# A change to a kernel

A Trainium2 kernel in raw Bass. Each change is traced through the code before it is run; then its result is given, and at the end why.

## The inputs

From the reference program:

~~~python
D_MODEL = 1024
BATCH = 1
SEQ = 512
DEPTH = 2
N_A_LAYERS = DEPTH // 2
N_B_LAYERS = DEPTH - N_A_LAYERS
EPS = 1e-6
A_HEADS = 8
A_DK = 128
A_DV = 256
A_QK_W = A_HEADS * A_DK
A_V_W = A_HEADS * A_DV
A_CONV_CH = 2 * A_QK_W + A_V_W
A_IN_W = A_CONV_CH + A_V_W + 2 * A_HEADS
CONV_W = 4
CHUNK = 64
B_Q_HEADS = 32
B_KV_HEADS = 4
B_GROUP = B_Q_HEADS // B_KV_HEADS
B_HD = 64
B_W = B_Q_HEADS * B_HD
B_KV_W = B_KV_HEADS * B_HD
WINDOW = 128
BLOCK = 128
N_BUCKETS = 32
MAX_DIST = 128
N_MIXERS = 2
POOL_WINDOWS = (2, 4, 8, 16)
N_POOL_GROUPS = len(POOL_WINDOWS)
POOL_GROUP_DIM = D_MODEL // N_POOL_GROUPS
CONV_KERNEL = 31
D_FF = ((8 * D_MODEL // 3 + 255) // 256) * 256
RMS_EPS = 1e-6
LN_EPS = 1e-5
FFN_RESIDUAL_WEIGHT = 0.5
N_POOL_LAYERS = len(range(0, DEPTH, N_MIXERS))
N_CONV_LAYERS = len(range(1, DEPTH, N_MIXERS))
_drawn_inputs = setup_inputs
def setup_inputs(seed=0):
    out = dict(first_inputs(seed))
    for name, value in second_inputs(seed + 1).items():
        if name != "x":
            out[name + "_2"] = value
    return out
def setup_inputs(seed=0):
    import zlib
    import numpy as np
    out = dict(_drawn_inputs(seed))
    spreads = {}
    factors = {'a_norm': 2.756,
     'a_o_gain': 4.891,
     'kv_norm': 8.0,
     'k_gain': 8.0,
     'b_norm': 8.0,
     'b_q_gain': 8.0,
     'b_sinks': 64.0,
     'pool_b_2': 200.0,
     'conv_b_pw1_2': 200.0,
     'conv_b_dw_2': 200.0,
     'conv_ln_b_2': 200.0,
     'conv_b_pw2_2': 200.0,
     'norm_g_2': 8.0,
     'ffn_w_in_2': 4.272,
     'ffn_w_out_2': 4.262,
     'pool_w_2': 2.956,
     'pool_scale_2': 32.184,
     'conv_w_pw1_2': 35.339,
     'conv_w_dw_2': 35.662,
     'conv_ln_g_2': 64.0,
     'conv_w_pw2_2': 26.998}
    for name, (base, spread) in spreads.items():
        noise = np.random.default_rng([zlib.crc32(name.encode()), seed]).standard_normal(out[name].shape)
        drawn = base * np.exp(spread * noise) if base else spread * noise
        out[name] = __import__('jax').numpy.asarray(drawn.astype(out[name].dtype))
    for name, factor in factors.items():
        out[name] = (out[name] * factor).astype(out[name].dtype)
    return out
~~~

## The kernel

This version passes the check below. Parts that the changes do not touch are left out, as marked.

~~~python
import math
from contextlib import ExitStack
import numpy as np
import concourse.bass as bass
from concourse import mybir
F32 = mybir.dt.float32
F32R = mybir.dt.float32r
ACT = mybir.ActivationFunctionType
ALU = mybir.AluOpType
P = 128
D = 1024
T = 512
KC = D // P
TC = T // P
A_HEADS, A_DK, A_DV, TAPS = 8, 128, 256, 4
A_QK_W, A_V_W = A_HEADS * A_DK, A_HEADS * A_DV
A_Z0 = 2 * A_QK_W + A_V_W
A_AB0 = A_Z0 + A_V_W
A_PAIRS = A_HEADS // 2
B_HEADS, B_KV, B_HD = 32, 4, 64
B_W, B_KV_W = B_HEADS * B_HD, B_KV * B_HD
WINDOW = 128
BUCKETS, MAX_DIST = 32, 128
FF = 2816
# ... lines 25 to 31 stand in the diff
TILE = 2048
MASKED = -1e30
EPS, LN_EPS = 1e-6, 1e-5
A_BODY = "IIIIIIOO"
A_TILES = "IIII" + A_BODY * (A_PAIRS - 1) + "IIOO"
B_STEPS = B_HEADS // 4
B_TILES = "II" + "IIO" * (B_STEPS - 1) + "O"
FF_TILES = "II" + "IIO" * (FF_STEPS - 1) + "O"
TILES = A_TILES + "II" + B_TILES
# ... lines 41 to 50 left out
T_PW1 = len(TILES)
TILES += "I" * 8
T_PW2 = len(TILES)
# ... lines 54 to 57 left out
CHUNK_CREDIT, SPLIT_CREDIT, IN_CREDIT, OUT_CREDIT = 1, 2, 4, 8
def chunks_before(t):
    return sum(CHUNKS[k] for k in TILES[:t])
def in_before(t):
    return 2 * TILES[:t].count("I")
# ... lines 63 to 66 left out
def at(f, t, i, period):
    return f(t) if i is None else i * (f(t + period) - f(t)) + f(t)
class Marks:
    def __init__(self, sem, names):
        self.sem, self.names = sem, names
        self.n, self.pos, self.next = len(names), {x: k for k, x in enumerate(names)}, 0
# ... lines 73 to 83 left out
    def before(self, eng, name, i=0):
# ... lines 85 to 93 left out
PARAMS = {}
# ... lines 95 to 100 left out
        PARAMS[name] = row
# ... lines 102 to 105 left out
        PARAMS[name] = row
        row += n
_place()
def build(nc, x, a_norm, a_w_in, a_conv, a_A_log, a_dt_bias, a_o_gain, a_w_out, kv_norm, w_kv,
# ... lines 110 to 113 left out
    with ctx:
        def sb(name, shape, dt=F32, into=ctx):
            return into.enter_context(nc.sbuf_tensor(name, shape, dt))
        def sem(name):
            return ctx.enter_context(nc.semaphore(name))
# ... lines 119 to 126 left out
        cols = sb("cols", [P, 5 * P])
        ident = sb("ident", [P, P])
        ones = sb("ones", [P, P])
# ... lines 130 to 134 left out
        block_mask = sb("block_mask", [P, LEVELS + 1, BK])
        eps = sb("eps", [P, 4])
# ... lines 137 to 147 left out
        with ExitStack() as s:
            n_sq = sb("n_sq", [P, 2, T], into=s)
            n_sum = sb("n_sum", [P, T], into=s)
            n_rb = sb("n_rb", [P, T], into=s)
            n_rstd = sb("n_rstd", [P, T], into=s)
            n_h = sb("n_h", [P, 2, T], into=s)
        with ExitStack() as s:
            sb("below_setup", [P, NORM_COLS], into=s)
            param_rows = sb("param_rows", [P, 5, P], into=s)
            x_tok = sb("x_tok", [P, TC, D], into=s)
# ... lines 158 to 179 left out
        binv_T, binv = b_wide[:, 0, 0:8 * BK], b_wide[:, 0, 8 * BK:16 * BK]
        bprod = b_wide[:, 1, 0:8 * BK]
        hinv, hprod = masked[:, 0, 0:16 * BK], masked[:, 1, 0:16 * BK]
# ... lines 183 to 205 left out
            f_hid = sb("f_hid", [P, 2, T], into=s)
            pool_g = sb("pool_g", [P, 4, TC, 256], into=s)
            pool_bs = sb("pool_bs", [P, KC], into=s)
            sb("above_b", [P, B_COLS - 4 * T - 4 * TC * 256 - KC], into=s)
            band = sb("band", [P, 4, TC, P + 2 * POOL_PAD], into=s)
        with ExitStack() as s:
            sb("below_d", [P, NORM_COLS], into=s)
# ... lines 213 to 224 stand in the diff
        rel_scratch = nc.dram_tensor("rel_scratch", [B_HEADS, 3 * P], F32, kind="Internal").ap()
        rel_band = bass.AP(tensor=rel_scratch.tensor, offset=0, ap=[[3 * P, B_HEADS], [1, P], [1, 2 * P]])
        gate_scratch = nc.dram_tensor("gate_scratch", [2, A_HEADS, T], F32, kind="Internal").ap()
        gate_rows = [bass.AP(tensor=gate_scratch.tensor, offset=u * A_HEADS * T, ap=[[T, A_HEADS], [0, P], [1, T]])
                     for u in range(2)]
        ps = ctx.enter_context(nc.psum_tensor("ps", [P, 8, T], F32))
        raw_loaded = [sem("raw_loaded0"), sem("raw_loaded1")]
# ... lines 232 to 234 left out
        in_free = sem("in_free")
# ... lines 236 to 239 left out
        sq_ready, sum_ready, stat_ready = sem("sq_ready"), sem("sum_ready"), sem("stat_ready")
        root_ready, inv_ready, wide_ready, bcast_ready, rstd_ready = (
            sem("root_ready"), sem("inv_ready"), sem("wide_ready"), sem("bcast_ready"), sem("rstd_ready"))
        hf_ready, h_hi_ready, h_ready = sem("hf_ready"), sem("h_hi_ready"), sem("h_ready")
        x_loaded, rows_clear, rows_loaded, small_loaded = (
            sem("x_loaded"), sem("rows_clear"), sem("rows_loaded"), sem("small_loaded"))
        cols_ready, x_ready = sem("cols_ready"), sem("x_ready")
        setup_pe, rel_ready, rel_stored = sem("setup_pe"), sem("rel_ready"), sem("rel_stored")
        rel_chain = sem("rel_chain")
        gate_stored, gate_loaded = sem("gate_stored"), sem("gate_loaded")
        SMALL = 16 * 5
# ... lines 251 to 259 stand in the diff
        out_stored, y_ready, y_pe = sem("out_stored"), sem("y_ready"), sem("y_pe")
        def col(name, k):
            c = PARAMS[name] + k
            return cols[:, c:c + 1]
        def cols256(w, c):
            return w[:, c].rearrange("(k p) n -> p k n", p=P)
        def rows256(w, r):
            return w[r, :].rearrange("(k p) n -> p k n", p=P)
        def load(sp, t, src, i=None, period=0):
            sp.wait_ge(lo_done, at(lambda u: u - 2 + SPLIT_CREDIT + 1, t, i, period))
            n = 1024 if len(src.shape) == 3 and src.shape[1] == 2 else 256
            dst = w_raw[:, t % 2].rearrange("p (k n) -> p k n", n=n)
            sp.dma_start(dst, src).then_inc(raw_loaded[t % 2], 16)
        def round_tile(act, t, i=None, period=0):
            act.wait_ge(raw_loaded[t % 2], at(lambda u: 16 * (u // 2 + 1), t, i, period))
            if t >= 2 or i is not None:
                act.wait_ge(chunk_done, at(lambda u: chunks_before(u - 1) + CHUNK_CREDIT, t, i, period))
            nc.scalar.activation(w_hi[:, t % 2], w_raw[:, t % 2], ACT.Copy).then_inc(hi_done, 1)
        def split_tile(dve, t, i=None, period=0):
            dve.wait_ge(hi_done, at(lambda u: u + 1, t, i, period))
            nc.vector.tensor_tensor(w_lo[:, t % 2], w_raw[:, t % 2], w_hi[:, t % 2].bitcast(F32),
                                    ALU.subtract).then_inc(lo_done, 1)
        def arriving(pe, h_from, wh, wl, banks):
            for k in range(KC):
                pe.wait_ge(h_ready, h_from + k + 1)
                for c in range(2):
                    w, dst = slice(k * 256 + c * P, k * 256 + c * P + P), ps[:, banks[c]]
                    nc.tensor.matmul(dst, wh[:, w], h_hi[:, k], start=k == 0, stop=False)
                    nc.tensor.matmul(dst, wh[:, w], h_lo[:, k], start=False, stop=False)
                    ins = nc.tensor.matmul(dst, wl[:, w], h_hi[:, k], start=False, stop=k == KC - 1)
                    if k == KC - 1:
                        ins.then_inc(chunk_done, 1)
        def products(dst, terms):
            for k, (wh, wl, xh, xl) in enumerate(terms):
                last = k == len(terms) - 1
                nc.tensor.matmul(dst, wh, xh, start=(k == 0), stop=False)
                nc.tensor.matmul(dst, wh, xl, start=False, stop=False)
                m = nc.tensor.matmul(dst, wl, xh, start=False, stop=last)
            return m
        def pe_tile(pe, t, i=None, period=0, h_from=None, all_free=False, between=None):
            kind, slot = TILES[t], t % 2
            pe.wait_ge(lo_done, at(lambda u: u + 1 + SPLIT_CREDIT, t, i, period))
            wh, wl = w_hi[:, slot], w_lo[:, slot]
            if kind == "I":
                bank = 2 * ((in_before(t) // 2) % 2)
                pe.wait_ge(in_free, at(in_before, t, i, period) + (IN_CREDIT if all_free else IN_CREDIT - 2))
                if h_from is not None:
                    arriving(pe, h_from, wh, wl, (bank, bank + 1))
                    return
                for c in range(2):
                    terms = []
                    for k in range(KC):
                        w = slice(k * 256 + c * P, k * 256 + c * P + P)
                        terms.append((wh[:, w], wl[:, w], h_hi[:, k], h_lo[:, k]))
                    products(ps[:, bank + c], terms).then_inc(chunk_done, 1)
                    if c == 0 and between is not None:
                        between()
            else:
                pe.wait_ge(pair_ready, at(lambda u: pairs_before(u) + 1, t, i, period))
                buf = pairs_before(t) % 2
                for n in range(8):
                    pe.wait_ge(out_free, at(out_before, t, i, period) + (n - 4 + OUT_CREDIT + 1))
                    terms = []
                    for k in range(2):
                        w = slice(k * D + n * P, k * D + n * P + P)
                        terms.append((wh[:, w], wl[:, w], a_hi[:, buf, k], a_lo[:, buf, k]))
                    products(ps[:, 4 + n % 4], terms).then_inc(chunk_done, 1)
        def add_chunks(dve, t, ns, i=None, period=0, scale=1.0, bias=None, stat=None):
            for n in ns:
                dve.wait_ge(chunk_done, at(chunks_before, t, i, period) + (n + 1 + CHUNK_CREDIT))
                src = ps[:, 4 + n % 4]
                if bias is not None:
                    ins = nc.vector.scalar_tensor_tensor(xT[:, n], src, col(bias, n), xT[:, n], ALU.add, ALU.add)
                else:
                    ins = nc.vector.scalar_tensor_tensor(xT[:, n], src, scale, xT[:, n], ALU.mult, ALU.add)
                ins.then_inc(out_free, 1)
                if stat is not None and n >= 2:
                    dve_sum(dve, stat, n - 1)
        def wait_chunk(eng, t, c, i=None, period=0):
            eng.wait_ge(chunk_done, at(chunks_before, t, i, period) + (c + 1 + CHUNK_CREDIT))
        def out_added(eng, t, n):
            eng.wait_ge(out_free, out_before(t) + n + 1 + OUT_CREDIT)
        def in_all_free(eng, t, i=None, period=0):
            eng.wait_ge(in_free, at(in_before, t, i, period) + IN_CREDIT)
        def out_all_free(eng, t, i=None, period=0):
            eng.wait_ge(out_free, at(out_before, t, i, period) + OUT_CREDIT)
        def act_squares(act, m, ready, src=None):
            for n in range(KC):
                ready(act, n)
                if n >= 2:
                    act.wait_ge(sum_ready, 7 * m + n - 1)
                elif m and n == 1:
                    act.wait_ge(stat_ready, m)
                elif m:
                    act.wait_ge(sum_ready, 7 * m)
                nc.scalar.activation(n_sq[:, n % 2], (xT if src is None else src)[:, n], ACT.Square).then_inc(sq_ready, 1)
        def pe_sums(pe, m, t, bank=6):
            out_all_free(pe, t)
            pe.wait_ge(total_ready, m + 1 if m < LN_STAT else m)
            for c in range(TC):
                ins = nc.tensor.matmul(ps[:, bank, c:c + 1], n_sum[:, c * P:c * P + P], ones[:, 0:1], start=True, stop=True)
            ins.then_inc(stat_ready, 1)
        def pe_stat(pe, m, t):
            pe_sums(pe, m, t)
            pe_spread(pe, m)
        def pe_spread(pe, m):
            pe.wait_ge(wide_ready, SPREAD.index(m) + 1)
            for c in range(TC):
                ins = nc.tensor.matmul(ps[:, 7, c * P:c * P + P], n_rb[:, c * P:c * P + P], ident[:],
                                       start=True, stop=True)
            ins.then_inc(bcast_ready, 1)
        def act_root(act, m, e=0, bank=6):
# ... lines 372 to 378 stand in the diff
            dve.wait_ge(sq_ready, 8 * m + n + 1)
            if n > 1:
                dve.wait_ge(sum_ready, 7 * m + n)
# ... lines 382 to 394 stand in the diff
        def dve_copied(dve, m):
            dve.wait_ge(bcast_ready, SPREAD.index(m) + 1)
# ... lines 397 to 406 stand in the diff
            if meanwhile is not None:
                meanwhile(dve)
            if copied:
                dve_copied(dve, m)
            else:
                dve.wait_ge(bcast_ready, SPREAD.index(m) + 1)
        def dve_h(dve, m, q, gain, prev_tile=None):
            rstd = n_rstd[:] if m in COPIED else ps[:, 7]
            if prev_tile is not None:
                wait_chunk(dve, prev_tile, 1)
            for n in range(KC + 1):
# ... lines 418 to 422 left out
                if n >= 1:
                    dve.wait_ge(h_hi_ready, 8 * q + n)
                    nc.vector.tensor_tensor(h_lo[:, n - 1], n_h[:, (n - 1) % 2],
                                            h_hi[:, n - 1].bitcast(F32), ALU.subtract).then_inc(h_ready, 1)
        def act_h(act, q, after={}):
            for n in range(KC):
                act.wait_ge(hf_ready, 8 * SCALED.index(q) + n + 1)
                nc.scalar.activation(h_hi[:, n], n_h[:, n % 2], ACT.Copy).then_inc(h_hi_ready, 1)
                if n in after:
                    after[n]()
        def act_gained(act, m, q, t, gain, last=None):
            for n in range(KC):
                out_added(act, t, n)
                nc.scalar.activation(h_hi[:, n], xT[:, n], ACT.Copy, scale=col(*gain(n))).then_inc(h_hi_ready, 1)
                if n == KC - 1 and last is not None:
                    round_tile(act, last)
                if n >= 2:
                    act.wait_ge(sum_ready, 7 * m + n - 1)
                else:
                    act.wait_ge(stat_ready, m)
                nc.scalar.activation(n_sq[:, n % 2], xT[:, n], ACT.Square).then_inc(sq_ready, 1)
        def dve_gained(dve, q, gain, add):
            for n in range(KC + 1):
                if n < KC:
                    add(n)
                if n >= 1:
                    dve.wait_ge(h_hi_ready, 8 * q + n)
                    nc.vector.scalar_tensor_tensor(h_lo[:, n - 1], xT[:, n - 1], col(*gain(n - 1)),
                                                   h_hi[:, n - 1].bitcast(F32), ALU.mult, ALU.subtract
                                                   ).then_inc(h_ready, 1)
        def gp_sums(pool, m):
            pool.wait_ge(stat_ready, m)
            for n in range(1, KC):
                pool.wait_ge(sq_ready, 8 * m + n + 1)
                if n > 1:
                    pool.wait_ge(sum_ready, 7 * m + n)
                ins = nc.gpsimd.tensor_tensor(n_sum[:], n_sq[:, 0] if n == 1 else n_sum[:], n_sq[:, n % 2], ALU.add)
                if n < KC - 1:
                    ins.then_inc(sum_ready, 2 if n == 1 else 1)
                else:
                    ins.then_inc(total_ready, 1)
        NA = len(A_BODY)
        heads = (0, 1)
        lv = range(1, LEVELS)
        ROWS = [slice(BK * n, BK * n + BK) for n in range(4)]
# ... lines 468 to 597 left out
        def pe_filler(pe, tiles, i=None, period=0, h_from=None):
            def parts():
                for u in tiles:
                    pe.wait_ge(lo_done, at(lambda w: w + 1 + SPLIT_CREDIT, u, i, period))
                    wh, wl = w_hi[:, u % 2], w_lo[:, u % 2]
                    if h_from is not None and u == tiles[0]:
                        pe.wait_ge(in_free, in_before(u) + IN_CREDIT)
# ... lines 605 to 608 left out
                    for c in range(2):
                        pe.wait_ge(in_free, at(in_before, u, i, period) + (c - 1 + IN_CREDIT))
                        for k in range(KC):
                            w, dst = slice(k * 256 + c * P, k * 256 + c * P + P), ps[:, c]
# ... lines 613 to 760 left out
        def act_take_q(act, c, i):
# ... lines 762 to 770 left out
            nc.scalar.activation(conv_in[:, c % 2, TAPS - 1:], ps[:, c % 2], ACT.Copy).then_inc(in_free, 1)
# ... lines 772 to 796 left out
        def act_a(act, i):
            fn = nc.scalar.activation
            last = last_pair(i)
            def take_z(c):
                t, r, period = a_tile_at(c // 2, i)
                wait_chunk(act, t, c % 2, r, period)
                fn(z_gate[:, c], ps[:, c % 2], ACT.Copy).then_inc(in_free, 1)
# ... lines 804 to 815 left out
            for c in (2, 3, 0, 1):
                a_pe.wait(act, f"ss{c}", i)
                e, scale = (1, 1.0 / A_DK) if c < 2 else (2, 1.0 / 64)
# ... lines 819 to 825 left out
            for a in heads:
                a_gp.wait(act, f"msk{a}", i)
                for c in range(TC):
                    ins = fn(decay[:, a, c * P:c * P + P], masked[:, a, c * P:c * P + P], ACT.Exp,
                             bias=gate["neg_cum"][:, c, bass.ds(i * 2 + a, 1)])
# ... lines 831 to 880 left out
            for a in heads:
                for d in range(2):
                    a_dve.wait(act, f"gt{a}{d}", i)
                    fn(a_hi[:, a, d], z_gate[:, 2 * a + d], ACT.Copy).then_inc(a_hi_ready, 1)
# ... lines 885 to 895 left out
        def dve_pair(dve, t, src, i=None, period=0):
            buf = pairs_before(t) % 2
            for d in range(2):
                dve.wait_ge(a_hi_ready, at(lambda u: 2 * pairs_before(u), t, i, period) + (d + 1))
                ins = nc.vector.tensor_tensor(a_lo[:, buf, d], src[:, d], a_hi[:, buf, d].bitcast(F32), ALU.subtract)
            ins.then_inc(pair_ready, 1)
        def dve_tap(dve, c, j, i, n=None):
            v = nc.vector
            if j == 0:
# ... lines 905 to 908 left out
                dve.wait_ge(in_free, at(in_before, t, r, period) + (2 + IN_CREDIT))
            w = (0, 8)[c == 2] if c < 4 else 16 + c - 4
            step = 2 if c < 4 else 4
            for u in range(2):
                src = conv_in[:, u, j:j + T]
                row = PARAMS["a_conv"] + j * 32 + w + u
                tap = cols[:, row:row + 1] if n is not None else cols[:, bass.ds(i * step + (row + step), 1)]
                dst = qkv[:, c + u]
# ... lines 917 to 939 left out
        def dve_a(dve, i):
# ... lines 941 to 954 left out
            for c in (2, 3, 0, 1):
                a_act.wait(dve, f"rs{c}", i)
                dst = qn[:, c] if c < 2 else qkv[:, c]
# ... lines 958 to 1129 left out
        def act_kv(act):
            fn = nc.scalar.activation
            round_tile(act, T_KV + 1)
            for c in range(4):
                wait_chunk(act, T_KV + c // 2, c % 2)
                fn(kvf[:, c], ps[:, c], ACT.Copy).then_inc(in_free, 1)
                if c < 2:
                    act.wait_ge(in_free, in_before(T_KV) + c + 1 + IN_CREDIT)
# ... lines 1138 to 1201 left out
        def pe_b(pe, j, pp):
# ... lines 1203 to 1206 left out
            def scores(b):
# ... lines 1208 to 1213 left out
                else:
                    b_dve.wait(pe, f"add{b - 1}{pp}", j)
# ... lines 1216 to 1272 left out
        def act_q_take(act, c, t, i, j, pp):
            wait_chunk(act, t, c, i, NB)
            q_act.done(f"sq{c}{pp}", nc.scalar.activation(q_sq[:, c], ps[:, c], ACT.Square))
            nc.scalar.activation(q_cur[:, 1 - pp, c], ps[:, c], ACT.Copy).then_inc(in_free, 1)
        def act_z_take(act, c, t, i, pp):
            wait_chunk(act, t, c, i, NB)
            nc.scalar.activation(zb_gate[:, 1 - pp, c], ps[:, c], ACT.Silu).then_inc(in_free, 1)
# ... lines 1280 to 1286 left out
        def act_b(act, j, pp):
# ... lines 1288 to 1324 left out
            for c in range(2):
                b_dve.wait(act, f"gt{c}{pp}", j)
                fn(a_hi[:, pp, c], zb_gate[:, pp, c], ACT.Copy).then_inc(a_hi_ready, 1)
# ... lines 1328 to 1416 left out
        def ff_silu(act, t, c, i=None):
            act.wait_ge(in_free, at(in_before, t, i, 6) + (c + 1 + IN_CREDIT))
            nc.scalar.activation(f_gate[:, c], f_gate[:, c], ACT.Silu).then_inc(f_silu, 1)
        def gp_gated(pool, f, s, i=None):
            for c in range(2):
                pool.wait_ge(f_silu, f_count(f, s, c, i))
                nc.gpsimd.tensor_tensor(f_gate[:, c], f_gate[:, c], n_rstd[:], ALU.mult).then_inc(f_gated, 1)
# ... lines 1424 to 1428 left out
        def ff_round(act, f, t, i=None):
            for c in range(2):
                act.wait_ge(in_free, at(in_before, t, i, 6) + (c + 3 + IN_CREDIT))
                buf = a_buf(f, t)
                nc.scalar.activation(a_hi[:, buf, c], f_hid[:, c], ACT.Copy).then_inc(a_hi_ready, 1)
# ... lines 1434 to 1457 left out
        def ff_scale(dve, t, c, i=None):
            wait_chunk(dve, t, c, i, 6)
            nc.vector.tensor_tensor(f_gate[:, c], ps[:, c], n_rstd[:], ALU.mult).then_inc(in_free, 1)
        def ff_product(dve, f, t, s, i=None):
            n = pairs_before(a_tile(f, t))
            dve.wait_ge(pair_ready, n if i is None else i * 2 + n)
            for c in range(2):
                wait_chunk(dve, t + 1, c, i, 6)
                dve.wait_ge(f_gated, f_count(f, s, c, i))
                nc.vector.tensor_tensor(f_hid[:, c], f_gate[:, c], ps[:, 2 + c], ALU.mult).then_inc(in_free, 1)
        def ff_pair(dve, f, t, i=None):
            u = a_tile(f, t)
            base, buf = pairs_before(u), pairs_before(u) % 2
            for d in range(2):
                n = 2 * base + d + 1
                dve.wait_ge(a_hi_ready, n if i is None else i * 4 + n)
# ... lines 1474 to 1512 left out
        def gp_pool_consts(pool):
# ... lines 1514 to 1521 left out
            for g in range(4):
# ... lines 1523 to 1535 left out
                step(pool.affine_select(out=band[:, g], in_=band[:, g], compare_op=ALU.is_ge, fill=0.0,
                                        base=half - POOL_PAD - 1, pattern=[[0, TC], [1, width_]],
# ... lines 1538 to 1544 left out
        def pe_pool(pe, q):
            mm = nc.tensor.matmul
            wh, wl = w_hi[:, T_POOL % 2], w_lo[:, T_POOL % 2]
            def by_matrix(g):
# ... lines 1549 to 1551 left out
                for c in range(TC):
# ... lines 1553 to 1557 left out
                    ins = products(ps[:, POOL_BANK[g] + c // 2, (c % 2) * 256:(c % 2) * 256 + 256], terms)
                ins.then_inc(pool_g_made, 1)
            def pooled(g):
                pe.wait_ge(pool_g_out, (1, 3, 3, 4)[g])
                for n in (2 * g, 2 * g + 1):
                    pe.wait_ge(out_free, out_before(T_POOL) + (n - 4 + OUT_CREDIT + 1))
                    dst = ps[:, 4 + n % 4]
                    src = lambda c: pool_g[:, g, c, (n % 2) * P:(n % 2) * P + P]
                    for c in range(TC):
                        mm(dst[:, c * P:c * P + P], src(c), band[:, g, c, POOL_PAD:POOL_PAD + P],
                           start=c == 0, stop=False)
                    for c in range(TC):
                        if c:
                            ins = mm(dst[:, c * P - POOL_PAD:c * P], src(c), band[:, g, c, 0:POOL_PAD],
                               start=False, stop=c == TC - 1)
                        if c < TC - 1:
                            mm(dst[:, c * P + P:c * P + P + POOL_PAD], src(c), band[:, g, c, POOL_PAD + P:],
# ... lines 1575 to 1582 left out
            pe_sums(pe, POOL_STAT, T_POOL, bank=4)
# ... lines 1584 to 1589 left out
        def act_pool_out(act, g):
            act.wait_ge(pool_g_made, g + 1)
            act.wait_ge(inv_ready, POOL_STAT + 1)
            for c in range(TC):
                b = POOL_BANK[g] + c // 2
                ins = nc.scalar.activation(pool_g[:, g, c], ps[:, b, (c % 2) * 256:(c % 2) * 256 + 256],
                                           ACT.Copy, scale=tok[:, 4 + c:5 + c])
            ins.then_inc(pool_g_out, 1)
        def act_pool(act, q):
            act_root(act, POOL_STAT, bank=4)
            for g in range(4):
                act_pool_out(act, g)
                for n in (2 * g, 2 * g + 1):
                    act.wait_ge(pool_step, 1)
                    act.wait_ge(h_ready, 8 * q + n + 1)
                    nc.scalar.activation(xT[:, n], xT[:, n], ACT.Identity, bias=pool_bs[:, n:n + 1]).then_inc(pool_biased, 1)
        def dve_pool(dve, q, gain):
            v = nc.vector
            b, c = PARAMS["pool_b"], PARAMS["pool_scale"]
            v.tensor_tensor(pool_bs[:], cols[:, b:b + KC], cols[:, c:c + KC], ALU.mult).then_inc(pool_step, 1)
            dve_inverse(dve, POOL_STAT)
            split_tile(dve, T_POOL + 1)
            def add(n):
                wait_chunk(dve, T_POOL, n)
                dve.wait_ge(pool_biased, n + 1)
                v.scalar_tensor_tensor(xT[:, n], ps[:, 4 + n % 4], col("pool_scale", n), xT[:, n], ALU.mult,
                                       ALU.add).then_inc(out_free, 1)
            dve_gained(dve, q, gain, add)
        NC = 2
        glu_act = sem("glu_act")
# ... lines 1620 to 1671 stand in the diff
            round_tile(act, t + 2, i, NC)
            for c in range(2):
                wait_chunk(act, t + 1, c, i, NC)
                act.wait_ge(in_free, at(in_before, t, i, NC) + (2 * c - 2 + IN_CREDIT))
# ... lines 1676 to 1696 stand in the diff
                                                          scale=col("ln_g", n)))
            def rounded(n):
                ln_act.wait(act, f"s{n}")
                buf = pairs_before(T_PW2 + n // 2) % 2
                nc.scalar.activation(a_hi[:, buf, n % 2], dw_y[:, n], ACT.Copy).then_inc(a_hi_ready, 1)
            for n in (0, 1):
                silu(n)
                rounded(n)
            round_tile(act, T_PW2 + 1)
# ... lines 1706 to 1710 left out
            for s in (2, 3):
                wait_chunk(act, T_PW2 + s - 2, 7)
                rounded(2 * s)
                rounded(2 * s + 1)
                round_tile(act, T_PW2 + s)
            round_tile(act, T_PW2 + 4)
        def dve_glu(dve, base, i=None):
            v, t = nc.vector, T_PW1 + base
            for c in range(2):
                n = base + c
                wait_chunk(dve, t, c, i, NC)
                dve.wait_ge(glu_act, n + 1 if i is None else i * 2 + (n + 1))
                g = glu[:, n:n + 1] if i is None else glu[:, bass.ds(i * 2 + n, 1)]
                bias = col("pw1_b", n) if i is None else cols[:, bass.ds(i * 2 + (PARAMS["pw1_b"] + n), 1)]
                src = ps[:, c:c + 1, :]
                v.scalar_tensor_tensor(g[:, :, DW_PAD:DW_PAD + T], src, bias, glu_s[:, c:c + 1], ALU.add,
# ... lines 1727 to 1737 stand in the diff
            for j in range(PE_TAPS, DW):
                if t is not None and j == (PE_TAPS + DW) // 2:
                    split_tile(dve, t + 1, i, NC)
                for c in range(2):
                    n = KC - 2 + c
                    y = dw_y[:, n:n + 1] if i is None else dw_y[:, bass.ds(i * 2 + c, 1)]
                    src = (glu[:, n:n + 1] if i is None else glu[:, bass.ds(i * 2 + c, 1)])[:, :, j:j + T]
                    tap = pc(PARAMS["dw"] + j * KC + c)
                    if j == PE_TAPS:
                        ins = v.tensor_scalar(y, src, tap, pc(PARAMS["dw_b"] + c), ALU.mult, ALU.add)
                    else:
                        done = 2 * (j - PE_TAPS) + c - 1
                        dve.wait_ge(dw_step, before * DW_STEPS + done if i is None else i * DW_STEPS + done)
                        ins = v.scalar_tensor_tensor(y, src, tap, y, ALU.mult, ALU.add)
                    ins.then_inc(dw_step, 1)
        def dve_taps_add(dve, i=None):
            for c in range(2):
                y = dw_y[:, KC - 2 + c:KC - 1 + c] if i is None else dw_y[:, bass.ds(i * 2 + c, 1)]
                done = DW_STEPS - 1 + c
                before = KC // 2 - 1
                dve.wait_ge(dw_step, before * DW_STEPS + done if i is None else i * DW_STEPS + done)
                dve.wait_ge(taps_done, KC + c + 1 if i is None else i * 2 + (c + 3))
# ... lines 1760 to 1768 stand in the diff
            split_tile(dve, T_PW1 + 1)
            split_tile(dve, T_PW1 + 2)
# ... lines 1771 to 1784 stand in the diff
                scaled(n)
            dve_pair(dve, T_PW2, dw_y[:, 0:2])
            split_tile(dve, T_PW2 + 1)
            scaled(4)
            scaled(5)
            dve_pair(dve, T_PW2 + 1, dw_y[:, 2:4])
            scaled(6)
            scaled(7)
            for s in range(3):
                add_chunks(dve, T_PW2 + s, range(0 if s == 0 else 2, 8))
                if s < 2:
                    add_chunks(dve, T_PW2 + s + 1, range(0, 2))
                    dve_pair(dve, T_PW2 + s + 2, dw_y[:, 2 * s + 4:2 * s + 6])
                    split_tile(dve, T_PW2 + s + 2)
            split_tile(dve, T_FF[3])
            dve_gained(dve, 8, gain_of("norm_g", 5 * KC), lambda n: add_chunks(dve, T_PW2 + 3, (n,), bias="pw2_b"))
# ... lines 1801 to 1805 left out
        def over_partitions(v, n):
            return bass.AP(tensor=v.tensor, offset=v.offset, ap=[[0, P], [1, n]])
        def act_loads(act):
            ld = lambda dst, src: act.dma_start(dst, src).then_inc(small_loaded, 16)
# ... lines 1810 to 1816 left out
        def load_rows(eng, half):
            n = 0
            for name, v, rows in (
# ... lines 1820 to 1833 left out
                r, b = PARAMS[name] % P, PARAMS[name] // P
# ... lines 1835 to 1840 left out
            dw = dw_w[0].rearrange("k (c p) -> (k c) p", p=P)
            eng.dma_start(param_rows[:, 1], dw[0:P]).then_inc(rows_loaded, 16)
            eng.dma_start(param_rows[0:DW_ROWS - P, 2], dw[P:DW_ROWS]).then_inc(rows_loaded, 16)
            for name, v in (("k_gain", k_gain.rearrange("(o d) -> o d", o=1)), ("q_gain", b_q_gain)):
                r = PARAMS[name] % P
# ... lines 1846 to 1938 left out
        def act_setup(act):
            act.sem_inc(in_free, IN_CREDIT)
        wab_round, wab_ready = sem("wab_round"), sem("wab_ready")
        def dve_setup(dve):
# ... lines 1943 to 1951 left out
            v.tensor_copy(cols[:], ps[:, 0:2].rearrange("p k t -> p (k t)")[:, 0:5 * P]).then_inc(cols_ready, 1)
        def dve_first_tile(dve):
            dve.wait_ge(wab_round, 1)
            nc.vector.tensor_tensor(wab_lo[:], wab_raw[:], wab_hi[:].bitcast(F32), ALU.subtract).then_inc(wab_ready, 1)
# ... lines 1956 to 1978 left out
        def act_output(act):
            for q in range(0, TC, 2):
                act.wait_ge(y_pe, q + 1)
                nc.scalar.activation(y_tok[:, q], ps[:, 2 * q:2 * q + 2].rearrange("p k t -> p (k t)"),
                                     ACT.Copy).then_inc(y_act, 1)
# ... lines 1984 to 2064 left out
        def _(pool):
# ... lines 2066 to 2073 left out
            def bias_load(j, pp):
                b_dve.before(pool, f"add3{pp}", j)
                pool.dma_start(bias_cur[:, pp], rel_band[bass.ds(j * 8 + 4 * pp, 4)].rearrange("h q s -> q h s")
# ... lines 2077 to 2085 left out
            gp_sums(pool, POOL_STAT)
# ... lines 2087 to 2094 left out
        def _(act):
# ... lines 2096 to 2099 left out
            nc.scalar.activation(wab_hi[:], wab_raw[:], ACT.Copy).then_inc(wab_round, 1)
            round_tile(act, 0)
            act_root(act, 0)
# ... lines 2103 to 2111 left out
            act_root(act, 1)
# ... lines 2113 to 2118 left out
            for pp in range(2):
                act_b(act, B_KV - 1, pp)
            act_gained(act, 2, 3, T_B_END - 1, gain_of("norm_g", 0), last=T_FF[0] + 1)
            act_ff(act, 0, 2)
            act_gained(act, POOL_STAT, 4, end_of(0), gain_of("norm_g", KC), last=T_POOL + 1)
            act_pool(act, 4)
            act_gained(act, 4, 5, T_POOL, gain_of("norm_g", 2 * KC), last=T_FF[1] + 1)
# ... lines 2126 to 2131 stand in the diff
            ln_act.begin(act)
            act_conv(act, 7)
            act_gained(act, 8, 8, T_PW2 + 3, gain_of("norm_g", 5 * KC), last=T_FF[3] + 1)
            act_ff(act, 3, 8)
            act_squares(act, 9, added(end_of(3)))
            act_root(act, 9)
            act_output(act)
        @block.vector
        def _(dve):
            dve_setup(dve)
            dve_rstd(dve, 0, meanwhile=dve_first_tile)
# ... lines 2143 to 2155 left out
            dve_rstd(dve, 1, copied=True)
# ... lines 2157 to 2168 left out
            dve_rstd(dve, 6)
            dve_h(dve, 6, 7, gain_of("norm_g", 4 * KC))
            ln_dve.begin(dve)
            dve.sem_inc(taps_added, 2)
            dve_conv(dve, 7)
            dve_ff(dve, 3, 8, dve_ff_stat(dve, 9))
            dve_rstd(dve, 9, copied=True)
            dve_output(dve, 9)
        @block.tensor
        def _(pe):
# ... lines 2179 to 2203 left out
            pe.sem_inc(taps_done, 2)
# ... lines 2205 to 2227 left out
~~~

## The check

Each version is built for the chip and then run in the instruction-level simulator with its race detector on. The run must end, and the outputs must be finite and agree with the reference within bounds. A version can fail by a data race, a semaphore race, a deadlock, NaN or inf, wrong values, a read of memory that it has not written, or a refusal by the build. The simulator fills memory that was never written with NaN and refuses most reads of bytes that still belong to an earlier tile. The race detector takes semaphore waits and drains, with what follows from them, as order. Queue order serves between TensorE's matmuls and transposes, except in the row-tile case below; on another engine it does not order a compute instruction's write after an earlier compute instruction's read, whatever the distance. It also counts as data races, when nothing orders them, two engines on one PSUM bank and 32-partition quadrant, reads included; two matmuls from different row tiles of one tiling mode into one bank and quadrant; and two Pool instructions in which different Q7 cores both read or both write the same 16 partitions, the cores being counted from each operand's start partition. A wait on an engine's compute instruction covers its earlier compute instructions. Most reads of SBUF or PSUM bytes last written under another tensor's name are refused, padding included.

## Change 1, to the kernel above

~~~diff
--- before.py
+++ after.py
@@ -25,7 +25,9 @@
 FF_STEPS = FF // 256
 DW = 31
 DW_PAD = DW // 2
-PE_TAPS = 11
+SHIFTS = 4
+PE_STEPS = 5
+PE_TAPS = SHIFTS * PE_STEPS
 POOL_PAD = 8
 LEVELS = 5
 BK = 32
@@ -213,12 +215,9 @@
             glu = sb("glu", [P, KC, T + 2 * DW_PAD], into=s)
             glu_s = sb("glu_s", [P, 2, T], into=s)
             dw_y = sb("dw_y", [P, KC, T], into=s)
-            glu_hi = sb("glu_hi", [P, 2, T + 2 * DW_PAD], F32R, into=s)
-            glu_lo = sb("glu_lo", [P, 2, T + 2 * DW_PAD], F32R, into=s)
-            taps_hi = sb("taps_hi", [P, PE_TAPS, KC], F32R, into=s)
-            taps_lo = sb("taps_lo", [P, PE_TAPS, KC], F32R, into=s)
-            diag_hi = sb("diag_hi", [P, 2, PE_TAPS, P], F32R, into=s)
-            diag_lo = sb("diag_lo", [P, 2, PE_TAPS, P], F32R, into=s)
+            shifted = sb("shifted", [P, 2, 4, T + PE_TAPS - SHIFTS], into=s)
+            taps_x = sb("taps_x", [P, 4, PE_STEPS, KC], into=s)
+            tap_blocks = sb("tap_blocks", [P, 2, 4 * PE_STEPS, BK], into=s)
         with ExitStack() as s:
             sb("below_out", [P, NORM_COLS], into=s)
             y_tok = sb("y_tok", [P, TC, D], into=s)
@@ -251,9 +250,10 @@
         FIRST_TILE = {1: T_KV, 6: T_PW1}
         LN_STAT = 7
         POOL_STAT = 3
-        COPIED = (1, 2, 4, 5, 7, 8, 9)
+        COPIED = (1, 2, 4, 5, 8, 9)
+        ROOTED = [m for m in range(10) if m != LN_STAT]
         SCALED = (0, 1, 2, 7)
-        SPREAD = [m for m in range(10) if m != POOL_STAT]
+        SPREAD = [m for m in range(10) if m not in (POOL_STAT, LN_STAT)]
         junk_ready = sem("junk_ready")
         total_ready = sem("total_ready")
         bias_loaded = [sem("bias_loaded0"), sem("bias_loaded1")]
@@ -372,7 +372,7 @@
             nc.scalar.activation(table_junk[:], eps[:, 0:1], ACT.Sqrt).then_inc(junk_ready, 1)
             act.wait_ge(stat_ready, m + 1)
             if m:
-                act.wait_ge(inv_ready, m)
+                act.wait_ge(inv_ready, ROOTED.index(m))
             nc.scalar.activation(tok[:, 0:4], ps[:, bank, 0:4], ACT.Sqrt, bias=eps[:, e:e + 1],
                                  scale=1.0 / D).then_inc(root_ready, 1)
         def dve_sum(dve, m, n):
@@ -382,13 +382,13 @@
             nc.vector.tensor_tensor(n_sum[:], n_sq[:, 0] if n == 1 else n_sum[:], n_sq[:, n % 2],
                                     ALU.add).then_inc(sum_ready, 2 if n == 1 else 1)
         def dve_inverse(dve, m):
-            dve.wait_ge(root_ready, m + 1)
+            dve.wait_ge(root_ready, ROOTED.index(m) + 1)
             if m:
                 dve.wait_ge(wide_ready, len([k for k in SPREAD if k < m]))
             nc.vector.reciprocal(tok[:, 4:8], tok[:, 0:4]).then_inc(inv_ready, 1)
         def dve_widen(dve, m):
             dve_inverse(dve, m)
-            dve.wait_ge(inv_ready, m + 1)
+            dve.wait_ge(inv_ready, ROOTED.index(m) + 1)
             nc.vector.tensor_copy(n_rb[:].rearrange("p (c q) -> p c q", q=P),
                                   tok[:, 4:8].rearrange("p (c o) -> p c o", o=1).to_broadcast([P, TC, P])
                                   ).then_inc(wide_ready, 1)
@@ -397,10 +397,9 @@
             nc.vector.tensor_copy(n_rstd[:], ps[:, 7]).then_inc(rstd_ready, 1)
             dve.wait_ge(rstd_ready, COPIED.index(m) + 1)
         def dve_rstd(dve, m, copied=False, meanwhile=None):
-            if m != LN_STAT:
-                dve.wait_ge(sq_ready, 8 * m + 8)
-                dve.wait_ge(sum_ready, 7 * m + 7)
-                nc.vector.tensor_tensor(n_sum[:], n_sum[:], n_sq[:, (KC - 1) % 2], ALU.add).then_inc(total_ready, 1)
+            dve.wait_ge(sq_ready, 8 * m + 8)
+            dve.wait_ge(sum_ready, 7 * m + 7)
+            nc.vector.tensor_tensor(n_sum[:], n_sum[:], n_sq[:, (KC - 1) % 2], ALU.add).then_inc(total_ready, 1)
             if m in FIRST_TILE:
                 split_tile(dve, FIRST_TILE[m])
             dve_widen(dve, m)
@@ -1620,52 +1619,70 @@
         glu_pad = sem("glu_pad")
         dw_step = sem("dw_step")
         taps_done, diag_ready = sem("taps_done"), sem("diag_ready")
-        glu_hi_done, glu_lo_done, taps_split = sem("glu_hi_done"), sem("glu_lo_done"), sem("taps_split")
         taps_added = sem("taps_added")
+        taps_moved, ln_logs, ln_rstd = sem("taps_moved"), sem("ln_logs"), sem("ln_rstd")
+        glu_moved = [sem("glu_moved0"), sem("glu_moved1")]
         DW_STEPS = 2 * (DW - PE_TAPS)
-        tap_rows = cols[:, PARAMS["dw"]:PARAMS["dw"] + PE_TAPS * KC]
+        GLU_MOVES = 16 * 4 * SHIFTS
         ln_pe = Marks(sem("ln_pe"), ["sum"])
         ln_dve = Marks(sem("ln_dve"), [f"c{n}" for n in range(KC)] + [f"n{n}" for n in range(KC)])
         ln_act = Marks(sem("ln_act"), [f"s{n}" for n in range(KC)])
         def pe_taps(pe, i=None):
-            pe.wait_ge(glu_lo_done, KC // 2 if i is None else i + 1)
             pe.wait_ge(taps_added, KC if i is None else i * 2 + 2)
             for c in range(2):
-                pe.wait_ge(diag_ready, 4 * (KC // 2) - 2 + 2 * c if i is None else i * 4 + (2 + 2 * c))
-                products(ps[:, 4 + c], [(diag_hi[:, c, j], diag_lo[:, c, j], glu_hi[:, c, j:j + T],
-                                         glu_lo[:, c, j:j + T]) for j in range(PE_TAPS)]).then_inc(taps_done, 1)
+                pe.wait_ge(diag_ready, KC - 1 + c if i is None else i * 2 + (1 + c))
+                pe.wait_ge(glu_moved[c], KC // 2 * GLU_MOVES if i is None else i * GLU_MOVES + GLU_MOVES)
+                for j in range(PE_STEPS):
+                    for g, r in enumerate(ROWS):
+                        ins = nc.tensor.matmul(ps[r, 4 + c], tap_blocks[:, c, g * PE_STEPS + j],
+                                               shifted[:, c, g, j * SHIFTS:j * SHIFTS + T], start=j == 0, stop=j == PE_STEPS - 1)
+                ins.then_inc(taps_done, 1)
         def pe_conv(pe, m, q):
             for k in range(NC):
                 pe_tile(pe, T_PW1 + k, h_from=8 * q if k == 0 else None)
             with pe.Fori(0, KC // 2 - 1) as i:
-                for k in range(NC):
-                    pe_tile(pe, T_PW1 + NC + k, i, NC, all_free=k == 0)
+                t = T_PW1 + NC
+                pe_tile(pe, t, i, NC, between=lambda: pe.wait_ge(in_free, at(in_before, t, i, NC) + IN_CREDIT))
                 pe_taps(pe, i)
-            pe_taps(pe)
+                pe_tile(pe, t + 1, i, NC)
             in_all_free(pe, T_PW2)
             for n in range(KC):
-                if n in (0, KC - 2):
-                    pe.wait_ge(taps_added, KC if n == 0 else KC + 2)
+                if n == 0:
+                    pe.wait_ge(taps_added, KC)
+                elif n == KC - 2:
+                    pe_taps(pe)
+                    pe.wait_ge(taps_added, KC + 2)
                 ins = nc.tensor.matmul(ps[:, 0], ones[:], dw_y[:, n], start=n == 0, stop=n == KC - 1)
             ln_pe.done("sum", ins)
             for n in range(KC):
                 pe.wait_ge(sq_ready, 8 * m + n + 1)
-                for c in range(TC):
-                    ins = nc.tensor.matmul(ps[:, 6, c:c + 1], n_sq[:, n % 2, c * P:c * P + P], ones[:, 0:1],
-                                           start=n == 0 and c == 0, stop=n == KC - 1 and c == TC - 1)
-                ins.then_inc(sum_ready if n < KC - 1 else stat_ready, 1)
-            pe_spread(pe, m)
+                nc.tensor.matmul(ps[:, 6], ones[:], n_sq[:, n % 2], start=n == 0, stop=n == KC - 1
+                                 ).then_inc(sum_ready if n < KC - 1 else stat_ready, 1)
             for s in range(4):
                 pe_tile(pe, T_PW2 + s)
         def gp_taps(pool):
-            pool.wait_ge(taps_split, 2)
+            pool.wait_ge(taps_moved, 16 * 4 * SHIFTS)
             with pool.Fori(0, KC // 2) as i:
                 for c in range(2):
                     pool.wait_ge(taps_done, i * 2 + (1 + c))
-                    for dst, src in ((diag_hi, taps_hi), (diag_lo, taps_lo)):
-                        tap = src[:, :, bass.ds(i * 2 + c, 1)].bitcast(F32).to_broadcast([P, PE_TAPS, P])
-                        nc.gpsimd.tensor_tensor(dst[:, c], ident[:].rearrange("p (o q) -> p o q", o=1)
-                                                .to_broadcast([P, PE_TAPS, P]), tap, ALU.mult).then_inc(diag_ready, 1)
+                    tap = (taps_x[:, :, :, bass.ds(i * 2 + c, 1)].rearrange("p g j o -> p (g j) o")
+                           .to_broadcast([P, 4 * PE_STEPS, BK]))
+                    nc.gpsimd.tensor_tensor(tap_blocks[:, c], block_mask[:, LEVELS:LEVELS + 1].to_broadcast([P, 4 * PE_STEPS, BK]),
+                                            tap, ALU.mult).then_inc(diag_ready, 1)
+        def act_taps(act):
+            tap_rows = cols[:, PARAMS["dw"]:PARAMS["dw"] + PE_TAPS * KC].rearrange("p (j u n) -> p u j n", u=SHIFTS, n=KC)
+            for u, to in enumerate(ROWS):
+                for g, r in enumerate(ROWS):
+                    act.dma_start(taps_x[to, g], tap_rows[r, u]).then_inc(taps_moved, 16)
+        def act_shifted(act, base, c, i=None):
+            n = base + c
+            act.wait_ge(in_free, at(in_before, T_PW1 + base, i, NC) + (2 * c + 2 + IN_CREDIT))
+            act.wait_ge(taps_done, n + 1 if i is None else i * 2 + (n + 1))
+            for u, to in enumerate(ROWS):
+                for g, r in enumerate(ROWS):
+                    src = glu[r, n:n + 1] if i is None else glu[r, bass.ds(i * 2 + n, 1)]
+                    act.dma_start(shifted[to, c, g], src[:, :, u:u + T + PE_TAPS - SHIFTS].rearrange("p o t -> p (o t)")
+                                  ).then_inc(glu_moved[c], 16)
         def act_glu(act, base, i=None):
             t = T_PW1 + base
             round_tile(act, t + 1, i, NC)
@@ -1676,21 +1693,16 @@
                 bias = (col("pw1_b", KC + base + c) if i is None
                         else cols[:, bass.ds(i * 2 + (PARAMS["pw1_b"] + KC + base + c), 1)])
                 nc.scalar.activation(glu_s[:, c], ps[:, 2 + c], ACT.Sigmoid, bias=bias).then_inc(glu_act, 1)
-        def act_glu_hi(act, i=None):
-            act.wait_ge(in_free, in_before(T_PW2) + IN_CREDIT if i is None
-                        else at(in_before, T_PW1 + NC, i, NC) + IN_CREDIT)
-            act.wait_ge(taps_done, KC if i is None else i * 2 + 2)
-            g = glu[:, KC - 2:KC] if i is None else glu[:, bass.ds(i * 2, 2)]
-            nc.scalar.activation(glu_hi[:], g, ACT.Copy).then_inc(glu_hi_done, 1)
+                act_shifted(act, base, c, i)
         def act_conv(act, m):
-            nc.scalar.activation(taps_hi[:].rearrange("p j n -> p (j n)"), tap_rows, ACT.Copy).then_inc(glu_hi_done, 1)
             act_glu(act, 0)
             with act.Fori(0, KC // 2 - 1) as i:
-                act_glu_hi(act, i)
                 act_glu(act, NC, i)
-            act_glu_hi(act)
             act_squares(act, m, lambda e, n: ln_dve.wait(e, f"c{n}"), dw_y)
-            act_root(act, m, 3)
+            act.wait_ge(stat_ready, m + 1)
+            nc.scalar.activation(n_rb[:], ps[:, 6], ACT.Ln, bias=eps[:, 3:4], scale=1.0 / D).then_inc(ln_logs, 1)
+            act.wait_ge(ln_logs, 1)
+            nc.scalar.activation(n_rstd[:], n_rb[:], ACT.Exp, scale=-0.5).then_inc(ln_rstd, 1)
             def silu(n):
                 ln_dve.wait(act, f"n{n}")
                 ln_act.done(f"s{n}", nc.scalar.activation(dw_y[:, n], dw_y[:, n], ACT.Silu, bias=col("ln_b", n),
@@ -1727,11 +1739,9 @@
                                        ALU.mult).then_inc(in_free, 2)
         def dve_taps(dve, i=None, t=None):
             v = nc.vector
-            dve.wait_ge(glu_hi_done, KC // 2 + 1 if i is None else i + 2)
-            g = glu[:, KC - 2:KC] if i is None else glu[:, bass.ds(i * 2, 2)]
-            v.tensor_tensor(glu_lo[:], g, glu_hi[:].bitcast(F32), ALU.subtract).then_inc(glu_lo_done, 1)
             if t is not None:
                 split_tile(dve, t, i, NC)
+            dve.wait_ge(in_free, in_before(T_PW2) + IN_CREDIT if i is None else at(in_before, T_PW1 + NC, i, NC) + IN_CREDIT)
             def pc(r):
                 return cols[:, r + KC - 2:r + KC - 1] if i is None else cols[:, bass.ds(i * 2 + r, 1)]
             before = KC // 2 - 1
@@ -1760,9 +1770,6 @@
                 nc.vector.tensor_tensor(y, y, ps[:, 4 + c:5 + c, :], ALU.add).then_inc(taps_added, 1)
         def dve_conv(dve, m):
             v = nc.vector
-            dve.wait_ge(glu_hi_done, 1)
-            v.tensor_tensor(taps_lo[:].rearrange("p j n -> p (j n)"), tap_rows, taps_hi[:].rearrange("p j n -> p (j n)").bitcast(F32),
-                            ALU.subtract).then_inc(taps_split, 2)
             v.memset(glu[:, :, 0:DW_PAD], 0.0).then_inc(glu_pad, 1)
             v.memset(glu[:, :, DW_PAD + T:], 0.0).then_inc(glu_pad, 1)
             dve.wait_ge(glu_pad, 2)
@@ -1771,14 +1778,14 @@
             dve_glu(dve, 0)
             with dve.Fori(0, KC // 2 - 1) as i:
                 dve_taps(dve, i, T_PW1 + NC + 1)
+                dve_taps_add(dve, i)
                 dve_glu(dve, NC, i)
-                dve_taps_add(dve, i)
             dve_taps(dve)
             dve_taps_add(dve)
             ln_pe.wait(dve, "sum")
             for n in range(KC):
                 ln_dve.done(f"c{n}", v.scalar_tensor_tensor(dw_y[:, n], ps[:, 0], -1.0 / D, dw_y[:, n], ALU.mult, ALU.add))
-            dve_rstd(dve, m, copied=True)
+            dve.wait_ge(ln_rstd, 1)
             def scaled(n):
                 ln_dve.done(f"n{n}", v.tensor_tensor(dw_y[:, n], dw_y[:, n], n_rstd[:], ALU.mult))
             for n in range(4):
@@ -2126,6 +2133,7 @@
             act_ff(act, 1, 4)
             act_gained(act, 5, 6, end_of(1), gain_of("norm_g", 3 * KC), last=T_FF[2] + 1)
             act_ff(act, 2, 5)
+            act_taps(act)
             act_squares(act, 6, added(end_of(2)))
             act_root(act, 6)
             act_h(act, 7)
~~~

### Trace

1. The diff, in order.
 - Constants: `SHIFTS = 4`, `PE_STEPS = 5`, `PE_TAPS` 11 to 20.
 - SBUF: `glu_hi/lo`, `taps_hi/lo` and `diag_hi/lo` go. `shifted` [P,2,4,528], `taps_x` [P,4,5,8] and `tap_blocks` [P,2,20,32] come.
 - Statistics: LN_STAT 7 leaves `COPIED` and `SPREAD`; `ROOTED` now indexes `root_ready` and `inv_ready`.
 - Semaphores: three go; `taps_moved`, `ln_logs`, `ln_rstd` and two `glu_moved` come.
 - `pe_taps`: 32-column matmuls into banks 4 and 5. `pe_conv`: taps run between the two tiles, with a `between` wait; the LN square sum goes to all of bank 6.
 - `gp_taps`: one product per channel. `act_taps` and `act_shifted`: DMAs on the ACT queue.
 - LN root: `Ln` into `n_rb`, `Exp` into `n_rstd`. DVE: `dve_taps_add` precedes `dve_glu`; `act_taps` sits before `act_squares(act, 6, ...)`.

2. Do the shapes and arithmetic agree? `shifted[32u+k, c, g, s]` holds `glu[32g+k, n, u+s]`. Its width is T+20-4 = 528; the last step reads 16:528. The largest source end is 3+528 = 531 of 542. `tap_rows` viewed as `p u j n` puts tap 4j+u at [u, j], and `taps_x[to, g]` is [32,5,8] on both sides. Contracting 128 rows sums the four u for each k, so partition 32g+m receives tap 4j+u times glu[u+4j+t], provided `block_mask[:, LEVELS]` is the repeated 32-wide identity. The lines that fill that mask are left out. With it, taps 0..19 are on PE and 20..30 on DVE.

3. Are the matmuls legal? Output rows start at 0, 32, 64, 96; each moving operand is 512 fp32, one bank. The Trainium skill's PSUM page makes `first_mm` clear per bank and quadrant, so four open groups in different quadrants do not clear each other. All use the whole 128 rows, so there is no pair of different row tiles. Matmuls complete in program order, so `taps_done` on the last covers the rest.

4. DMA counts: sixteen DMAs at 16 give 256 = `GLU_MOVES`, and likewise 256 for `taps_moved`. Could later increments meet an earlier wait? The second batch for c waits `taps_done` 3+c, which PE raises only after its wait for 256 on that c. Four batches reach 1024, the final wait. Each batch is complete before another starts, so the waits are unambiguous.

5. Who has written `glu` before the DMA? `act_shifted` waits in_before(T_PW1+base)+2c+2+IN_CREDIT; `dve_glu` adds 2 per c, so channel c is done. The memsets of the pads precede `dve_glu` behind `glu_pad`, and so are covered. Overwriting `shifted[:, c]` waits `taps_done`: base 0 wants 1 and 2 (the initial credit), trip 0 wants 3 and 4, trip 2 wants 7 and 8. `tap_blocks` similarly waits 1,2 then up to 7,8 on Pool, and PE wants `diag_ready` 1,2 and finally 7,8.

6. Is the relaxed tile start safe? Tile T_PW1+2 uses banks 0 and 1 and waits in_before+2. The first `dve_glu` call, c=0, supplies that value after reading bank 0, and after ACT's read of bank 2, which it waits for through `glu_act`. Chunk 0 writes bank 0; `between` then waits for in_before+4 before chunk 1 writes bank 1. Tile t+1's wait is the same total, so banks 2 and 3 are free. This holds for every trip, each adding 4.

7. Does the new order deadlock? Trip 0: PE does tile T_PW1+2, whose split is in the prologue. `pe_taps(0)` needs `taps_added` 2 (credit), `diag_ready` and the prologue's moves. DVE splits T_PW1+3 after ACT's first round in the trip, then T_PW1+4 after ACT's second round, which needs only tile T_PW1+2 finished. `dve_taps_add(0)` needs taps 3 and 4, issued before PE's second tile. Then PE does T_PW1+3, ACT the sigmoid, DVE the glu, ACT the moves. The middle trip shifts every count by one period. In the last trip the second split is T_PW2. After the loop PE waits `taps_added` 8 = 2+6, then the final taps, then 10. No cycle appears.

8. `dw_step`: DW_STEPS = 22; `dve_taps_add` waits 21 and 22 plus 22 per trip, matching the last step of each c. The split inside falls at j = 25. The new `in_free` wait covers the glu write before the taps read it.

9. Statistic indices. Before m=8 there are seven roots and seven inverses (0..6); `act_root(8)` waits inv 7, `dve_inverse(8)` waits root 8 and wide 6 (0,1,2,4,5,6). `pe_spread(8)` wants wide 7, and `rstd_ready` wants 5 after four earlier copies. `total_ready` wants 8 after seven, plus its own. `act_pool_out` still wants 4, and `ROOTED.index(3)+1` is 4. No count is off.

10. LN path. Bank 6 was read by `act_root(6)`, earlier on ACT than the squares PE awaits. ACT's Ln waits `stat_ready` 8, which follows PE's spread 6 read of `n_rb`. Exp waits `ln_logs`. Earlier readers of `n_rstd` lie in FF 2, behind the chain to `ln_dve`. DVE waits `ln_rstd`; that also covers ACT's square reads and its own centred writes. Could T_PW2 overwrite bank 6 under Ln? That tile waits `pair_ready`, which follows `a_hi_ready`, raised by ACT after Exp. ACT is strict FIFO by the skill, and a wait on its compute instruction covers its earlier compute instructions. Closed. The eps column is the one the old LN root used.

11. `act_taps` runs while FF 2 may still be draining. Does `taps_x` lie under live data? From the section base the widths are glu 4336, glu_s 1024, dw_y 4096, shifted 4224, so `taps_x` starts at 13680. The 4T term in `above_b` points to `f_gate` and `f_hid` in the first 2048 columns. `pool_g` ends at 6144; band lies above B's columns and is finished before FF 1. So the early write meets only buffers whose last use ACT has already followed. The section shrinks from 17432 to 15120 columns.

12. Operand forms: Pool reads SBUF only and each core keeps its partitions; `(g j)` merges strides 40 and 8. The `p (o t)` merge has o of size one, dynamic offset along the free axis; the builder's handling is not printed, but the geometry is plain. Five semaphores replace three; the total is not printed.

13. Weighing: the riskiest access is the repeated DMA into `shifted` while PE reads it, closed by `act.wait_ge(taps_done, ...)` against `glu_moved`. What remains open is the unseen fill of the identity mask and the builder's acceptance of the size-one merge. The forecast is a pass.

Verdict before the run: it passes the check (chance of passing: 75 in 100).

### Result

The version passed the check. It also gave the right result on a Trainium2 chip.

## Why change 1 passed

A near version failed with a data race:

~~~text
RaceCondition: Single-core race (core 0)
READ(glu) without proper synchronization with prior op WRITE(glu) which is DVE instruction #1979, but this READ is only synchronized with DVE instructions through #1978.
[cut]
~~~

From that version to this one:

~~~diff
--- before.py
+++ after.py
@@ -389,5 +389,5 @@
         def dve_widen(dve, m):
             dve_inverse(dve, m)
-            dve.wait_ge(inv_ready, m + 1)
+            dve.wait_ge(inv_ready, ROOTED.index(m) + 1)
             nc.vector.tensor_copy(n_rb[:].rearrange("p (c q) -> p c q", q=P),
                                   tok[:, 4:8].rearrange("p (c o) -> p c o", o=1).to_broadcast([P, TC, P])
@@ -1742,4 +1742,5 @@
             if t is not None:
                 split_tile(dve, t, i, NC)
+            dve.wait_ge(in_free, in_before(T_PW2) + IN_CREDIT if i is None else at(in_before, T_PW1 + NC, i, NC) + IN_CREDIT)
             def pc(r):
                 return cols[:, r + KC - 2:r + KC - 1] if i is None else cols[:, bass.ds(i * 2 + r, 1)]
~~~

The riskiest spot is DVE reading its own `glu` writes. The removed lines waited on `glu_hi_done`, and ACT raised that after its `in_free` wait, so they ordered those writes. The line now doing it is `dve.wait_ge(in_free, in_before(T_PW2) + IN_CREDIT if i is None else ...)`, a count reached only when both `dve_glu` writes have finished.

Without it the near version raced. In the loop, `split_tile` gives an order indirectly: its `hi_done` comes after ACT's `act_shifted` wait for channel c = 1. The final `dve_taps(dve)` has no split. There DVE's last wait in `dve_glu` is on `glu_act`, which ACT raised after waiting for channel 0. So #1978 is likely the channel 0 write, #1979 the channel 1 write, and the reader the channel 1 tap at `j == PE_TAPS`. The message does not name the reader's engine, but the tap is the only `glu` read that lost its wait, so the report bears out that same-engine queue order is not synchronization for this read. The Trainium skill's VectorE page says likewise that the drain does not make such a read safe.

The other differing line prevents a later hang, not run: at m = 8 the old wait asked `inv_ready` 9, while only 8 increments existed; `ROOTED.index(8) + 1` is 8.

The trace in hindsight. The forecast was right. Step 8 decided it, naming the new `in_free` wait as cover for the `glu` write, though without running the final `dve_taps(dve)`, where the near version most likely failed. Step 9 counted seven inverses before m = 8; with the one of m = 8 itself that makes the 8 which the wait in `dve_widen` asks, a wait the step does not name.



Step 2 rested on the left-out fill of `block_mask`, step 11 on left-out section layout, and step 12 on unprinted builder behaviour and the semaphore total. The pass settles the size-one merge and the semaphore total for the build. The right values, in the simulator and on the chip, settle the mask.

To carry over. When a change removes a cross-engine handshake, find which same-engine read after write on VectorE it also ordered, and check the peeled last call separately, since other waits inside the loop may hide the gap.
